# A change to a kernel

A Trainium2 kernel in Tile for eight cores. Each change is traced through the code before it is run; then its result is given, and at the end why.

## The inputs

From the reference program:

~~~python
D_MODEL = 1024
BATCH = 1
SEQ = 512
DEPTH = 2
HEAD_DIM = 64
N_HEADS_A = D_MODEL // (2 * HEAD_DIM)
N_HEADS_B = D_MODEL // (2 * HEAD_DIM)
N_KV_B = N_HEADS_B // 4
N_HEADS_C = D_MODEL // HEAD_DIM
WINDOW_B = 128
DILATION_PAIRS = ((128, 1), (512, 4), (2048, 16))
BLOCK = 128
D_FF = 4 * D_MODEL
EPS = 1e-6
EVEN_IN_WIDTH = 3 * N_HEADS_A * HEAD_DIM + N_HEADS_B * HEAD_DIM + 2 * N_KV_B * HEAD_DIM
EVEN_MIX_WIDTH = (N_HEADS_A + N_HEADS_B) * HEAD_DIM
ODD_IN_WIDTH = 3 * N_HEADS_C * HEAD_DIM + N_HEADS_C
ODD_MIX_WIDTH = N_HEADS_C * HEAD_DIM
kernel_name = "hybrid_dilated_swa_sink_fox_sqrelu"
_drawn_inputs = setup_float32
def setup_float32(seed: int = 0) -> dict:
    key = jax.random.key(0)
    ks = jax.random.split(key, 18)
    n_even = (DEPTH + 1) // 2
    n_odd = DEPTH // 2
    d = D_MODEL
    def nrm(k, shape, fan_in):
        return jax.random.normal(k, shape, jnp.float32) * fan_in ** -0.5
    def gain(k, shape):
        return 1.0 + 0.02 * jax.random.normal(k, shape, jnp.float32)
    return {
        "x": jax.random.normal(ks[0], (BATCH, SEQ, d), jnp.float32),
        "g_mix": gain(ks[1], (DEPTH, d)),
        "g_mlp": gain(ks[2], (DEPTH, d)),
        "w_in_even": nrm(ks[3], (n_even, d, EVEN_IN_WIDTH), d),
        "a_q_gain": gain(ks[4], (n_even, HEAD_DIM)),
        "a_k_gain": gain(ks[5], (n_even, HEAD_DIM)),
        "b_q_gain": gain(ks[6], (n_even, HEAD_DIM)),
        "b_k_gain": gain(ks[7], (n_even, HEAD_DIM)),
        "b_sinks": 0.5 * jax.random.normal(ks[8], (n_even, N_HEADS_B), jnp.float32),
        "w_out_even": nrm(ks[9], (n_even, EVEN_MIX_WIDTH, d), EVEN_MIX_WIDTH),
        "w_in_odd": nrm(ks[10], (n_odd, d, ODD_IN_WIDTH), d),
        "b_forget": jax.random.uniform(ks[11], (n_odd, N_HEADS_C), jnp.float32, 2.0, 6.0),
        "c_q_gain": gain(ks[12], (n_odd, HEAD_DIM)),
        "c_k_gain": gain(ks[13], (n_odd, HEAD_DIM)),
        "w_out_odd": nrm(ks[14], (n_odd, ODD_MIX_WIDTH, d), ODD_MIX_WIDTH),
        "w_up": nrm(ks[15], (DEPTH, d, D_FF), d),
        "w_down": nrm(ks[16], (DEPTH, D_FF, d), D_FF),
    }
def setup_float32(seed=0):
    import zlib
    import numpy as np
    out = dict(_drawn_inputs(seed))
    spreads = {}
    factors = {'g_mix': 4.632,
     'a_q_gain': 8.0,
     'a_k_gain': 8.0,
     'b_q_gain': 8.0,
     'b_k_gain': 8.0,
     'c_q_gain': 8.0,
     'c_k_gain': 8.0,
     'b_sinks': 64.0}
    for name, (base, spread) in spreads.items():
        noise = np.random.default_rng([zlib.crc32(name.encode()), seed]).standard_normal(out[name].shape)
        drawn = base * np.exp(spread * noise) if base else spread * noise
        out[name] = __import__('jax').numpy.asarray(drawn.astype(out[name].dtype))
    for name, factor in factors.items():
        out[name] = (out[name] * factor).astype(out[name].dtype)
    return out
def setup_inputs():
    return {k: jnp.asarray(v).astype(jnp.bfloat16) for k, v in setup_float32(0).items()}
~~~

## The kernel

This version passes the check below.

~~~python
import math
import numpy as np
import ml_dtypes
from concourse import bass, mybir
ALL = ("core_a", "core_b", "hbm")
F32 = mybir.dt.float32
BF = mybir.dt.bfloat16
FP = mybir.dt.float16
FR = mybir.dt.float32r
ALU = mybir.AluOpType
AF = mybir.ActivationFunctionType
EPS = 1e-6
NEG = -1.0e30
BIG = 3.0e38
def input_shard_spec():
    return {
        "g_mlp": (None, ALL),
        "w_out_even": (None, None, ALL),
        "w_out_odd": (None, None, ALL),
        "w_up": (None, None, ALL),
        "w_down": (None, ALL, None),
    }
def _tables():
    p = np.arange(128)[:, None]
    ta = np.full((8, 128, 512), NEG, np.float32)
    tb = np.full((8, 128, 256), NEG, np.float32)
    da = 384 + p - np.arange(512)[None, :]
    db = 128 + p - np.arange(256)[None, :]
    mult = np.zeros(da.shape)
    mult += (da >= 0) & (da <= 128)
    mult += (da >= 0) & (da % 4 == 0) & (da <= 512)
    mult += (da >= 0) & (da % 16 == 0) & (da <= 2048)
    ok = mult > 0
    okb = (db >= 0) & (db < 128)
    slopes = 2.0 ** (-8.0 * np.arange(1, 17) / 16)
    for c in range(8):
        ta[c][ok] = (np.log(np.maximum(mult, 1)) - slopes[8 + c] * da)[ok]
        tb[c][okb] = (-slopes[c] * db)[okb]
    return ta, tb
def _consts():
    c = np.zeros((128, 896), np.float32)
    c[:, 0:128] = np.eye(128)
    c[0:64, 128:192] = 1.0
    c[64:128, 192:256] = 1.0
    q, k = np.arange(128)[:, None], np.arange(128)[None, :]
    c[:, 256:384] = np.where(k > q, NEG, 0.0)
    c[:, 384:512] = np.where(q <= k, 1.0, 0.0)
    c[:, 512:896] = 1.0
    return c.astype(ml_dtypes.bfloat16)
def kernel(tc, ins, outs):
    nc = tc.nc
    out = outs[0]
    ta_np, tb_np = _tables()
    ta_d = nc.inline_tensor(ta_np, name="tab_a")
    tb_d = nc.inline_tensor(tb_np, name="tab_b")
    cst_d = nc.inline_tensor(_consts(), name="cst")
    G = [list(range(8))]
    with tc.sbuf_pool(name="sb", bufs=1) as sb, tc.psum_pool(name="ps", bufs=1) as ps:
        def T(shape, dt, name):
            return sb.tile(shape, dt, name=name)
        def W(shape, dt, tag, bufs):
            return sb.tile(shape, dt, name=tag, tag=tag, bufs=bufs)
        def mm():
            return ps.tile([128, 512], F32, name="mm", tag="mm", bufs=3)
        def sc():
            return ps.tile([128, 512], F32, name="sc", tag="sc", bufs=3)
        def tp(dt=BF):
            return ps.tile([128, 8, 128], dt, name="sc", tag="sc", bufs=3)
        def sm():
            return ps.tile([128, 512], F32, name="sm", tag="sm", bufs=2)
        x = ins["x"][0]
        xt = W([128, 4, 1024], BF, "big", 1)
        cst = T([128, 896], BF, "cst")
        rows = T([16, 128], BF, "rows")
        nc.sync.dma_start(out=rows[0:8, :], in_=ins["g_mix"][0].rearrange("(a b) -> a b", a=8))
        nc.scalar.dma_start(out=cst[:, 0:256], in_=cst_d[:, 0:256])
        for t in range(2):
            nc.scalar.dma_start(out=xt[:, t, :], in_=x[t * 128:(t + 1) * 128, :])
        nc.scalar.preload_act_table_set("natural_log_exp_and_others")
        pid = nc.sync.partition_id()
        ident = cst[:, 0:128]
        bdones = cst[:, 128:256]
        maskneg = cst[:, 256:384]
        trione = cst[:, 384:896]
        w0 = W([128, 8, 384], BF, "win", 1)
        we = ins["w_in_even"][0].rearrange("(kt p) n -> p kt n", p=128)
        kv = nc.s_assert_within(pid >> 2, 0, 1, skip_runtime_bounds_check_because="the core index is below 8")
        def load_w0(*sl):
            for lo, off in sl:
                nc.sync.dma_start(out=w0[:, :, lo:lo + 64], in_=we[:, :, bass.ds(off, 64)])
        load_w0((0, pid * 64), (64, pid * 64 + 1536), (128, pid * 64 + 512), (192, kv * 64 + 2048))
        for t in range(2, 4):
            nc.sync.dma_start(out=xt[:, t, :], in_=x[t * 128:(t + 1) * 128, :])
        load_w0((256, pid * 64 + 1024), (320, kv * 64 + 2176))
        rows2 = T([16, 128], BF, "rows2")
        nc.gpsimd.dma_start(out=rows2[0:2, :], in_=ins["g_mlp"][:, :])
        for r, (a, b) in enumerate((("a_q_gain", "b_q_gain"), ("a_k_gain", "b_k_gain"))):
            nc.gpsimd.dma_start(out=rows2[3 + r:4 + r, 0:64], in_=ins[a][:, :])
            nc.gpsimd.dma_start(out=rows2[3 + r:4 + r, 64:128], in_=ins[b][:, :])
        for r, a in enumerate(("c_q_gain", "c_k_gain")):
            nc.gpsimd.dma_start(out=rows2[5 + r:6 + r, :].rearrange("a (o n) -> a o n", o=2), in_=ins[a][:, :].rearrange("a (o n) -> a o n", o=1).to_broadcast([1, 2, 64]))
        TA = T([128, 512], F32, "TA")
        TB = T([128, 256], F32, "TB")
        sinkr = T([128, 1], BF, "sinkr")
        nc.sync.dma_start(out=rows2[2:3, :], in_=ins["g_mix"][1:2, bass.ds(pid * 128, 128)])
        nc.sync.dma_start(out=sinkr[:], in_=ins["b_sinks"][:, bass.ds(pid, 1)].partition_broadcast(128).rearrange("p a b -> p (a b)"))
        nc.sync.dma_start(out=TA[:], in_=ta_d[bass.ds(pid, 1)].rearrange("a p k -> (a p) k"))
        nc.sync.dma_start(out=TB[:], in_=tb_d[bass.ds(pid, 1)].rearrange("a p k -> (a p) k"))
        xc = T([128, 4, 128], BF, "xc")
        nc.sync.dma_start(out=xc[:], in_=x[:, bass.ds(pid * 128, 128)].rearrange("(t p) d -> p t d", p=128))
        wo0 = T([128, 8, 128], BF, "wo0")
        woe = ins["w_out_even"][0]
        for i in range(2):
            nc.sync.dma_start(out=wo0[i * 64:(i + 1) * 64], in_=woe[i * 512:(i + 1) * 512, :].rearrange("(r p) n -> p r n", p=64))
        wu, wd = [], []
        def load_mlp(l):
            u = T([128, 8, 512], BF, "wu0") if l == 0 else W([128, 8, 512], BF, "big", 1)
            d = T([128, 4, 1024], BF, "wd0") if l == 0 else W([128, 4, 1024], BF, "big2", 1)
            wu.append(u)
            wd.append(d)
            us_, ds_ = ins["w_up"][l].rearrange("(kt p) n -> p kt n", p=128), ins["w_down"][l].rearrange("(kt p) n -> p kt n", p=128)
            nu, nd = (8, 1) if l == 0 else (2, 1)
            return [(u[:, i:i + nu, :], us_[:, i:i + nu, :]) for i in range(0, 8, nu)] + \
                [(d[:, i:i + nd, :], ds_[:, i:i + nd, :]) for i in range(0, 4, nd)]
        later = []
        def feed(ap):
            if later:
                dst, src = later.pop(0)
                nc.gpsimd.tensor_copy(dst[:, 0, 0:1], ap)
                nc.sync.dma_start(out=dst, in_=src)
        first = load_mlp(0)
        nc.sync.dma_start(out=first[0][0], in_=first[0][1])
        nc.sync.dma_start(out=cst[:, 256:896], in_=cst_d[:, 256:896])
        epsb = T([128, 1], F32, "epsb")
        nc.vector.memset(epsb[:], EPS)
        eps2b = T([128, 1], F32, "eps2b")
        nc.vector.memset(eps2b[:], EPS * EPS)
        eps8 = T([8, 128], BF, "eps8")
        nc.vector.memset(eps8[:], EPS * 64.0 / 1024.0)
        wz = T([128, 256], BF, "wz")
        nc.vector.memset(wz[:], 0.0)
        onesc = T([128, 1], BF, "onesc")
        nc.vector.memset(onesc[:], 1.0)
        ones8 = T([8, 128], F32, "ones8")
        nc.vector.memset(ones8[:], 1.0)
        NH, HT = 2, 256
        yall = [[T([128, 8, HT], FP, f"yall{l}{h}") for h in range(NH)] for l in range(2)]
        x1all = [[T([128, 8, HT], BF, f"x1all{l}{h}") for h in range(NH)] for l in range(2)]
        prt = [[T([128, 8, HT], BF, f"prt{l}{h}") for h in range(NH - l)] for l in range(2)]
        ss1 = [[T([8, HT], F32, f"ss1_{l}{h}") for h in range(NH)] for l in range(2)]
        x2all = [T([128, 8, HT], FP, f"x2all{h}") for h in range(NH)]
        ss2 = [T([8, HT], F32, f"ss2_{h}") for h in range(NH)]
        oall = T([128, 2, 8, 128], BF, "oall")
        prc = [T([128, 8, 128], BF, f"prc{c}") for c in range(2)]
        oac = [T([128, 8, 128], BF, f"oac{c}") for c in range(2)]
        shared = [t[:] for t in (*yall[0], *yall[1], *x1all[0], *x1all[1], *prt[0], *prt[1],
                                 *ss1[0], *ss1[1], *x2all, *ss2, oall, *prc, *oac)]
        with tc.collective(replica_groups=G, shared_outs=shared, sems=len(shared)) as cc:
            sems = iter(cc.sems)
            def bcast(dst, src, **kw):
                s = next(sems)
                inc = cc.remote_dma_broadcast_einops(dst[:], src[:], remote_sem=s, **kw)
                cc.wait_inc(s, inc, acquire=[dst[:]])
            wh = T([128, 8, 384], FP, "wh")
            wl = T([128, 8, 256], FP, "wl")
            gc = T([128, 16], F32, "gc")
            gsm = T([128, 3, 8], F32, "gsm")
            gt = T([128, 2, 8], F32, "gt")
            gq = T([128, 2], F32, "gq")
            nsink = T([128, 1], F32, "nsink")
            bdr = T([128, 128], FR, "bdr")
            ident16 = T([128, 128], FP, "ident16")
            xres = [T([128, HT], F32, f"xres{h}") for h in range(NH)]
            xg = [T([128, HT], F32, f"xg{h}") for h in range(NH)]
            def gains_first():
                gp = tp()
                nc.tensor.transpose(gp[:, 0, 0:8], rows[0:8, :], ident[0:8, 0:8])
                nc.vector.tensor_copy(gsm[:, 2, :], gp[:, 0, 0:8])
                nc.vector.tensor_scalar(gt[:, 0, :], gsm[:, 2, :], 2097153.0, None, ALU.mult)
                nc.vector.tensor_tensor(gt[:, 1, :], gt[:, 0, :], gsm[:, 2, :], ALU.subtract)
                nc.vector.tensor_tensor(gsm[:, 0, :], gt[:, 0, :], gt[:, 1, :], ALU.subtract)
                nc.vector.tensor_tensor(gsm[:, 1, :], gsm[:, 2, :], gsm[:, 0, :], ALU.subtract)
            def fold():
                for m in range(2):
                    for kt in range(8):
                        cs = slice(m * 128, m * 128 + 128)
                        nc.vector.tensor_scalar(wh[:, kt, cs], w0[:, kt, cs], gsm[:, 0, kt:kt + 1], None, ALU.mult)
                        if kt == 7:
                            nc.vector.tensor_scalar(wl[:, kt, cs], w0[:, kt, cs], gsm[:, 1, kt:kt + 1], None, ALU.mult)
                        elif kt >= 5:
                            nc.gpsimd.tensor_scalar(wl[:, kt, cs], w0[:, kt, cs], gsm[:, 1, kt:kt + 1], None, ALU.mult)
                        else:
                            nc.scalar.activation(wl[:, kt, cs], w0[:, kt, cs], AF.Copy, scale=gsm[:, 1, kt:kt + 1])
                for kt in range(8):
                    last = nc.vector.tensor_scalar(wh[:, kt, 256:384], w0[:, kt, 256:384], gsm[:, 2, kt:kt + 1], None, ALU.mult)
                return last
            def gains_rest():
                gp = tp()
                nc.tensor.transpose(gp[:, 0, 0:7], rows2[0:7, :], ident[0:7, 0:7])
                nc.vector.tensor_copy(gc[:, 8:15], gp[:, 0, 0:7])
                nc.vector.tensor_scalar(gq[:], gc[:, 11:15:2], 0.125, None, ALU.mult)
                nc.vector.tensor_scalar(nsink[:], sinkr[:], -1.0, None, ALU.mult)
            def residual(h):
                r = tp()
                for i in range(2):
                    nc.tensor.transpose(r[:, i, :], xc[:, 2 * h + i, :], ident)
                nc.vector.tensor_copy(xres[h][:], r[:, 0:2, :])
                nc.scalar.activation(xg[h][:], xres[h][:], AF.Copy, scale=gc[:, 8:9])
            qT = [T([128, 512], (F32, FP)[l], f"qT{l}") for l in range(2)]
            kT = [T([128, 512], (F32, FP)[l], f"kT{l}") for l in range(2)]
            V = [T([128, 4, 128], FP, f"V{l}") for l in range(2)]
            rst0 = [T([128, 2], F32, f"rst{h}") for h in range(NH)]
            e0 = [T([128, 2], BF, f"e0{h}") for h in range(NH)]
            ncum = T([128, 2, 512], F32, "ncum")
            lhi = T([128, 4, 2], BF, "lhi")
            llo = T([128, 4, 2], BF, "llo")
            xT0w = W([128, 4, 1024], BF, "big2", 1)
            xT0 = [xT0w[:, 2 * h:2 * h + 2, :].rearrange("p a (k t) -> p (a k) t", t=HT) for h in range(NH)]
            marks = {}
            def prep_t(h):
                for g in range(2):
                    p = tp()
                    for i in range(2):
                        for k in range(4):
                            nc.tensor.transpose(p[:, 2 * k + i, :], xt[:, 2 * h + i, (4 * g + k) * 128:(4 * g + k + 1) * 128], ident)
                        yield
                    dst = xT0[h][:, 4 * g:4 * g + 4, :]
                    src = p[:].rearrange("p (k i) t -> p k (i t)", k=4)
                    if g == 0 or h == 1:
                        nc.vector.tensor_copy(dst, src)
                    else:
                        nc.scalar.copy(dst, src)
            def prep_s(h):
                ssx = T([128, 2], F32, f"ssx{h}")
                for i in range(2):
                    t = 2 * h + i
                    junk = W([128, 8, HT], BF, "snd", 2)[:, 0:4, :].rearrange("p a b -> p (a b)")
                    if i == 1:
                        nc.scalar.activation(junk, xt[:, t, :], AF.Square, accum_out=ssx[:, i:i + 1])
                    else:
                        nc.vector.tensor_tensor_reduce(junk, xt[:, t, :], xt[:, t, :], 1.0, 0.0, ALU.mult, ALU.add, ssx[:, i:i + 1])
                nc.vector.tensor_scalar(e0[h][:], ssx[:], EPS / 16.0, 64.0 * EPS * EPS, ALU.mult, ALU.add)
                nc.scalar.activation(rst0[h][:], ssx[:], AF.Ln, bias=epsb[:], scale=1.0 / 1024)
                nc.scalar.activation(rst0[h][:], rst0[h][:], AF.Exp, scale=-0.5)
            def qkv(l, h, xT, w):
                nv = 128 if l == 0 else 130
                qk = [mm(), mm()]
                vv = mm()
                sq = W([128, 512], FR, "sq", 2)
                rs = W([128, 512], F32, "rs", 2)
                hs = slice(2 * h, 2 * h + 2)
                v3 = vv[:, 0:2 * nv].rearrange("p (i n) -> p i n", i=2)
                if l == 1:
                    sb8 = T([8, HT], BF, f"sb8{h}")
                    rv = T([128, 2], F32, f"rv{h}")
                    nc.gpsimd.tensor_copy(sb8[:], ss2[h][:])
                def proj(m):
                    n = 0
                    for pi, wp in enumerate(w):
                        for kt in range(8):
                            nc.tensor.matmul(qk[m][:, 0:HT], wp[:, kt, m * 128:(m + 1) * 128], xT[:, kt, :],
                                             start=kt == 0 and pi == 0, stop=kt == 7 and pi == len(w) - 1)
                            n += 1
                            if n % 4 == 0:
                                yield
                    nc.scalar.activation(sq[:, m * HT:(m + 1) * HT], qk[m][:, 0:HT], AF.Square)
                def vals():
                    for i in range(2):
                        for kt in range(8):
                            nc.tensor.matmul(vv[:, i * nv:(i + 1) * nv], xT[:, kt, i * 128:(i + 1) * 128], w[0][:, kt, 256:256 + nv], start=kt == 0, stop=kt == 7)
                        yield
                    if l == 0:
                        for i in range(2):
                            nc.vector.tensor_scalar(V[0][:, 2 * h + i, :], v3[:, i, :], rst0[h][:, i:i + 1], None, ALU.mult)
                def norm(m):
                    ms = sm()
                    cs = slice(m * HT, (m + 1) * HT)
                    nc.tensor.matmul(ms[:, 0:HT], bdr[:], sq[:, cs], start=True, stop=False)
                    if l == 0:
                        for i in range(2):
                            nc.tensor.matmul(ms[:, i * 128:(i + 1) * 128], e0[h][:, i:i + 1].to_broadcast([128, 128]), ident, start=False, stop=i == 1)
                    else:
                        nc.tensor.matmul(ms[:, 0:HT], eps8[:], sb8[:], start=False, stop=True)
                    nc.scalar.activation(rs[:, cs], ms[:, 0:HT], AF.Ln, bias=eps2b[:] if l == 1 else 0.0, scale=1.0 / 64)
                    marks[l, h, m] = nc.scalar.activation(rs[:, cs], rs[:, cs], AF.Exp, scale=-0.5)
                    if m == 0:
                        nc.vector.scalar_tensor_tensor(qT[l][:, h * HT:(h + 1) * HT], qk[0][:, 0:HT], gq[:, l:l + 1], rs[:, 0:HT], ALU.mult, ALU.mult)
                    else:
                        nc.vector.scalar_tensor_tensor(kT[l][:, h * HT:(h + 1) * HT], qk[1][:, 0:HT], gc[:, 12 + 2 * l:13 + 2 * l], rs[:, HT:512], ALU.mult, ALU.mult)
                def gate_rs():
                    rp = sm()
                    for i in range(2):
                        nc.tensor.matmul(rp[:, i:i + 1], ss2[h][:, i * 128:(i + 1) * 128], ones8[:, 0:1], start=True, stop=True)
                    nc.scalar.activation(rv[:], rp[:, 0:2], AF.Ln, bias=epsb[:], scale=1.0 / 1024)
                    nc.scalar.activation(rv[:], rv[:], AF.Exp, scale=-0.5)
                def gate_vals():
                    z = T([128, 2, 2], F32, f"z{h}")
                    for i in range(2):
                        nc.vector.scalar_tensor_tensor(z[:, i, :], v3[:, i, 128:130], rv[:, i:i + 1], bfr[:], ALU.mult, ALU.add)
                    az = T([128, 2, 2], F32, f"az{h}")
                    nc.scalar.activation(az[:], z[:], AF.Abs)
                    nc.scalar.activation(az[:], az[:], AF.Exp, scale=-1.0)
                    nc.scalar.activation(az[:], az[:], AF.Ln, bias=1.0)
                    lf = T([128, 2, 2], F32, f"lf{h}")
                    nc.vector.scalar_tensor_tensor(lf[:], z[:], 0.0, az[:], ALU.min, ALU.subtract)
                    nc.vector.tensor_copy(lhi[:, hs, :], lf[:])
                    nc.vector.tensor_tensor(llo[:, hs, :], lf[:], lhi[:, hs, :], ALU.subtract)
                    for i in range(2):
                        nc.vector.tensor_scalar(V[1][:, 2 * h + i, :], v3[:, i, 0:128], rv[:, i:i + 1], None, ALU.mult)
                def cumsum():
                    for hd in range(2):
                        cp = sc()
                        lo = h * HT
                        for j in range(2):
                            src = trione[:, 0:HT - j * 128]
                            for part in (lhi, llo):
                                nc.tensor.matmul(cp[:, j * 128:HT], part[:, 2 * h + j, hd:hd + 1].to_broadcast([128, 128]), src,
                                                 start=j == 0 and part is lhi, stop=j == 1 and part is llo)
                        if h == 0:
                            nc.scalar.mul(ncum[:, hd, 0:HT], cp[:, 0:HT], -1.0)
                        else:
                            nc.vector.tensor_scalar(ncum[:, hd, lo:lo + HT], cp[:, 0:HT], -1.0, ncum[:, hd, lo - 1:lo], ALU.mult, ALU.add)
                        yield
                if l == 0:
                    yield from proj(0)
                    yield from proj(1)
                    norm(0)
                    vg = vals()
                    next(vg)
                    yield
                    norm(1)
                    yield from vg
                else:
                    if h == 0:
                        gate_rs()
                    yield from vals()
                    if h == 1:
                        gate_rs()
                    gate_vals()
                    yield from proj(0)
                    pk = proj(1)
                    next(pk)
                    norm(0)
                    yield
                    yield from pk
                    yield from cumsum()
                    norm(1)
                    yield
            ybf = [[T([128, HT], FP, f"ybf{l}{h}") for h in range(NH)] for l in range(2)]
            def softmax(l, t, hd, n, s, bias, sink):
                nm = f"{l}{t}{hd}"
                S = W([128, 520], F32, "S", 3)
                neg = T([128, 1], F32, "neg" + nm)
                P = W([128, 520], FP, "P", 4)
                den = T([128, 1], F32, "den" + nm)
                if sink:
                    nc.gpsimd.tensor_copy(S[:, n:n + 1], nsink[:])
                nc.vector.tensor_tensor_reduce(S[:, 0:n], s[:, 0:n], bias, -1.0, nsink[:] if sink else BIG, ALU.add, ALU.min, neg[:])
                ne = n + (1 if sink else 0)
                nc.scalar.activation(P[:, 0:ne], S[:, 0:ne], AF.Exp, bias=neg[:], scale=-1.0, accum_out=den[:])
                nc.vector.reciprocal(den[:], den[:])
                nc.vector.tensor_scalar(P[:, 0:n], P[:, 0:n], den[:], None, ALU.mult)
                return P
            def attn(l, h):
                yp = sm()
                blocks = []
                for i in range(2):
                    t = 2 * h + i
                    ts = slice(t * 128, (t + 1) * 128)
                    for hd in range(2):
                        j0 = max(t - 1, 0) if (l == 0 and hd == 1) else 0
                        n = (t + 1 - j0) * 128
                        ph = slice(hd * 64, hd * 64 + 64)
                        s = sc()
                        nc.tensor.matmul(s[:, 0:n], qT[l][ph, ts], kT[l][ph, j0 * 128:(t + 1) * 128], start=True, stop=l == 0)
                        if l == 1:
                            nc.tensor.matmul(s[:, n - 128:n], ident, maskneg, start=False, stop=True)
                            bias = ncum[:, hd, 0:n]
                        elif hd == 0:
                            bias = TA[:, (3 - t) * 128:512]
                        else:
                            bias = TB[:, 256 - n:256]
                        P = softmax(l, t, hd, n, s, bias, l == 0 and hd == 1)
                        blocks.append((i, hd, j0, n // 128, P))
                        yield
                prev = None
                def pv():
                    i, hd, j0, nb, PT = prev
                    ph = slice(hd * 64, hd * 64 + 64)
                    for b in range(nb):
                        nc.tensor.matmul(yp[ph, i * 128:(i + 1) * 128], V[l][:, j0 + b, ph], PT[:, b, :], start=b == 0, stop=b == nb - 1)
                for bi, (i, hd, j0, nb, P) in enumerate(blocks):
                    PT = W([128, 4, 128], FP, "PT", 4)
                    p = tp(FP)
                    for b in range(nb):
                        nc.tensor.transpose(p[:, b, :], P[:, b * 128:(b + 1) * 128], ident16[:])
                    if bi % 2 == 0:
                        nc.vector.tensor_copy(PT[:, 0:nb, :], p[:, 0:nb, :])
                    else:
                        nc.scalar.copy(PT[:, 0:nb, :], p[:, 0:nb, :])
                    yield
                    if prev is not None:
                        pv()
                    prev = (i, hd, j0, nb, PT)
                yield
                pv()
                nc.vector.tensor_copy(ybf[l][h][:], yp[:, 0:HT])
                bcast(yall[l][h], ybf[l][h], repeat="R p f -> S p R f")
                yield
            x1 = [[T([128, HT], F32, f"x1_{l}{h}") for h in range(NH)] for l in range(2)]
            r2 = [[T([128, HT], F32, f"r2_{l}{h}") for h in range(NH)] for l in range(2)]
            def stats(src, dst, ny=2):
                s2 = W([128, HT], BF, "s2", 2)
                nc.scalar.activation(s2[:], src[:], AF.Square)
                for _ in range(ny):
                    yield
                sp = sm()
                nc.tensor.matmul(sp[0:1, 0:HT], onesc[:], s2[:], start=True, stop=True)
                sr = W([1, HT], F32, "sr", 2)
                nc.scalar.copy(sr[:], sp[0:1, 0:HT])
                bcast(dst, sr, repeat="R p f -> S (R p) f")
                yield
            def outproj(l, h):
                op = sc()
                for r in range(8):
                    nc.tensor.matmul(op[:, 0:HT], wo[l][:, r, :], yall[l][h][:, r, :], start=r == 0, stop=r == 7)
                pay = T([128, HT], BF, f"pay{l}{h}")
                nc.vector.scalar_tensor_tensor(pay[:], op[:, 0:HT], gc[:, 8 + l:9 + l], xg[h][:], ALU.mult, ALU.add)
                bcast(x1all[l][h], pay, repeat="R p f -> S p R f")
                nc.vector.tensor_tensor(x1[l][h][:], op[:, 0:HT], xres[h][:], ALU.add)
                yield from stats(x1[l][h], ss1[l][h], 4)
            def rstd2(l, h):
                sp = sm()
                nc.tensor.matmul(sp[:, 0:HT], ones8[:], ss1[l][h][:], start=True, stop=True)
                nc.scalar.activation(r2[l][h][:], sp[:, 0:HT], AF.Ln, bias=epsb[:], scale=1.0 / 1024)
                nc.scalar.activation(r2[l][h][:], r2[l][h][:], AF.Exp, scale=-1.0)
            def mlp_up(l, h, us):
                for mp in range(2):
                    u = mm()
                    for m in range(2):
                        for kt in range(8):
                            mi = 2 * mp + m
                            nc.tensor.matmul(u[:, m * HT:(m + 1) * HT], wu[l][:, kt, mi * 128:(mi + 1) * 128], x1all[l][h][:, kt, :], start=kt == 0, stop=kt == 7)
                            if kt % 4 == 3:
                                yield
                    ur = W([128, 512], FP, "ur", 2)
                    nc.scalar.activation(ur[:], u[:], AF.Relu)
                    nc.vector.tensor_tensor(us[:, 2 * mp:2 * mp + 2, :].rearrange("p a b -> p (a b)"), ur[:], ur[:], ALU.mult)
                    feed(ur[:, 0:1])
            def mlp(l, h):
                us = W([128, 4, HT], BF, "us", 2)
                yield from mlp_up(l, h, us)
                snd = W([128, 8, HT], BF, "snd", 2)
                for mp in range(4):
                    if mp == 2:
                        rstd2(l, h)
                    d = mm()
                    for m in range(2):
                        mi = 2 * mp + m
                        for kt in range(4):
                            nc.tensor.matmul(d[:, m * HT:(m + 1) * HT], wd[l][:, kt, mi * 128:(mi + 1) * 128], us[:, kt, :], start=kt == 0, stop=kt == 3)
                        yield
                    dst = snd[:, 2 * mp:2 * mp + 2, :].rearrange("p a b -> p (a b)")
                    if mp % 2 == 0:
                        nc.vector.tensor_copy(dst, d[:])
                    else:
                        nc.scalar.copy(dst, d[:])
                    if mp < 3:
                        feed(dst[:, 0:1])
                bcast(prt[l][h], snd, rearrange="R p S f -> S p R f")
            def mlp_last():
                us = W([128, 4, HT], BF, "us", 2)
                yield from mlp_up(1, 1, us)
                for c in range(2):
                    if c == 1:
                        rstd2(1, 1)
                    snd = W([128, 8, HT], BF, "snd", 2)
                    for q in range(2):
                        d = mm()
                        for m in range(4):
                            mi = 4 * q + m
                            for kt in range(4):
                                nc.tensor.matmul(d[:, m * 128:(m + 1) * 128], wd[1][:, kt, mi * 128:(mi + 1) * 128], us[:, kt, c * 128:(c + 1) * 128], start=kt == 0, stop=kt == 3)
                            if m % 2:
                                yield
                        dst = snd[:, 2 * q:2 * q + 2, :].rearrange("p a b -> p (a b)")
                        nc.vector.tensor_copy(dst[:, 0:256], d[:, 0:256])
                        nc.scalar.copy(dst[:, 256:512], d[:, 256:512])
                    bcast(prc[c], snd[:, 0:4, :].rearrange("p a (b f) -> p (a b) f", f=128), rearrange="R p S f -> S p R f")
            def fin_last(c):
                sp = sm()
                for r in range(8):
                    nc.tensor.matmul(sp[:, 0:128], ident, prc[c][:, r, :], start=r == 0, stop=r == 7)
                cs = slice(c * 128, (c + 1) * 128)
                tmp = W([128, HT], F32, "tmp", 2)
                nc.vector.tensor_tensor(tmp[:, 0:128], sp[:, 0:128], r2[1][1][:, cs], ALU.mult)
                ob = T([128, 128], BF, f"obc{c}")
                nc.vector.tensor_tensor(ob[:], tmp[:, 0:128], x1[1][1][:, cs], ALU.add)
                yield
                p = tp()
                nc.tensor.transpose(p[:, 0, :], ob[:], ident)
                ot = T([128, 128], BF, f"otc{c}")
                nc.vector.tensor_copy(ot[:], p[:, 0, :])
                bcast(oac[c], ot, repeat="R p f -> S p R f")
                nc.sync.dma_start(out=out[0, HT + c * 128:HT + (c + 1) * 128, :], in_=oac[c][:].rearrange("p r f -> p (r f)"))
                yield
            def fin(l, h):
                if l == 0:
                    x1g = W([128, HT], F32, "x1g", 1)
                    nc.scalar.activation(x1g[:], x1[0][h][:], AF.Copy, scale=gc[:, 10:11])
                    r2g = W([128, HT], F32, "r2g", 1)
                    nc.scalar.activation(r2g[:], r2[0][h][:], AF.Copy, scale=gc[:, 10:11])
                sp = sm()
                for r in range(8):
                    nc.tensor.matmul(sp[:, 0:HT], ident, prt[l][h][:, r, :], start=r == 0, stop=r == 7)
                tmp = W([128, HT], F32, "tmp", 2)
                if l == 0:
                    nc.vector.tensor_tensor(tmp[:], sp[:, 0:HT], r2g[:], ALU.mult)
                    pay = T([128, HT], FP, f"pay2{h}")
                    nc.vector.tensor_tensor(pay[:], tmp[:], x1g[:], ALU.add)
                    bcast(x2all[h], pay, repeat="R p f -> S p R f")
                    tmp2 = W([128, HT], F32, "tmp", 2)
                    nc.vector.tensor_tensor(tmp2[:], sp[:, 0:HT], r2[0][h][:], ALU.mult)
                    nc.vector.tensor_tensor(xres[h][:], tmp2[:], x1[0][h][:], ALU.add)
                    nc.scalar.activation(xg[h][:], xres[h][:], AF.Copy, scale=gc[:, 9:10])
                    yield from stats(xres[h], ss2[h], 5)
                    return
                nc.vector.tensor_tensor(tmp[:], sp[:, 0:HT], r2[l][h][:], ALU.mult)
                ob = T([128, HT], BF, f"ob{h}")
                nc.vector.tensor_tensor(ob[:], tmp[:], x1[1][h][:], ALU.add)
                yield
                yield
                p = tp()
                for i in range(2):
                    nc.tensor.transpose(p[:, i, :], ob[:, i * 128:(i + 1) * 128], ident)
                ot = T([128, 2, 128], BF, f"ot{h}")
                nc.vector.tensor_copy(ot[:], p[:, 0:2, :])
                bcast(oall, ot, repeat="R p t f -> S p t R f")
                nc.sync.dma_start(out=out[0, h * HT:(h + 1) * HT, :].rearrange("(t p) d -> p t d", p=128),
                                  in_=oall[:].rearrange("p t r f -> p t (r f)"))
            w1 = W([128, 8, 386], BF, "win", 1)
            wodd = ins["w_in_odd"][0].rearrange("(kt p) n -> p kt n", p=128)
            bfr = T([128, 2], BF, "bfr")
            wo1 = T([128, 8, 128], BF, "wo1")
            wo = [wo0, wo1]
            def run(g, n=10 ** 6):
                for _ in range(n):
                    if next(g, True):
                        return
            def weave(main, bg, n=1):
                for _ in main:
                    run(bg, n)
            def chain(*gs):
                for g in gs:
                    yield from g
            def each(f, *a):
                f(*a)
                yield
            def warm(n, pool=sm):
                p = pool()
                for _ in range(n):
                    nc.tensor.matmul(p[:, 0:256], wz[:, 0:128], wz[:], start=True, stop=True)
            with tc.manual_schedule(engines={mybir.EngineType.PE}):
                warm(8)
                gains_first()
                prep_s(0)
                warm(4)
                run(prep_t(0))
                nc.vector.tensor_copy(bdr[:], bdones)
                nc.vector.tensor_copy(ident16[:], ident)
                fold()
                for s in range(3):
                    nc.sync.dma_start(out=w1[:, :, s * 128:(s + 1) * 128], in_=wodd[:, :, bass.ds(pid * 128 + s * 1024, 128)])
                nc.sync.dma_start(out=w1[:, :, 384:386], in_=wodd[:, :, bass.ds(pid * 2 + 3072, 2)])
                last = nc.sync.dma_start(out=bfr[:], in_=ins["b_forget"][:, bass.ds(pid * 2, 2)].partition_broadcast(128).rearrange("p a b -> p (a b)"))
                g = qkv(0, 0, xT0[0], [wh, wl])
                run(g, 4)
                run(prep_t(1))
                run(g, 4)
                gains_rest()
                run(g)
                with tc.issue_after(marks[0, 0, 1].ins):
                    prep_s(1)
                residual(0)
                bg = qkv(0, 1, xT0[1], [wh, wl])
                run(bg, 2)
                a0 = attn(0, 0)
                run(a0, 3)
                run(bg, 1)
                run(a0, 1)
                run(bg, 1)
                run(a0, 1)
                run(bg, 1)
                run(a0, 2)
                run(bg, 1)
                run(a0, 1)
                run(bg, 1)
                run(a0)
                for dst, src in first[1:]:
                    nc.gpsimd.tensor_copy(dst[:, 0, 0:1], ybf[0][0][:, 0:1])
                    nc.sync.dma_start(out=dst, in_=src)
                run(bg)
                woo = ins["w_out_odd"][0].rearrange("(kt p) n -> p kt n", p=128)
                later.extend([(wo1[:, i:i + 4, :], woo[:, i:i + 4, :]) for i in (0, 4)] + load_mlp(1))
                a1 = attn(0, 1)
                run(a1, 2)
                o0 = outproj(0, 0)
                run(o0, 1)
                run(a1, 2)
                run(a1, 2)
                m0 = mlp(0, 0)
                run(a1, 2)
                run(m0, 1)
                run(a1)
                run(m0, 1)
                run(o0)
                residual(1)
                run(m0, 6)
                weave(outproj(0, 1), m0)
                run(m0)
                m1 = mlp(0, 1)
                run(m1, 8)
                weave(fin(0, 0), m1)
                run(m1)
                g = qkv(1, 0, x2all[0], [w1])
                run(g)
                f = fin(0, 1)
                run(f, 1)
                warm(2, mm)
                a0 = attn(1, 0)
                run(a0, 4)
                run(f)
                warm(3, mm)
                run(a0)
                bg = qkv(1, 1, x2all[1], [w1])
                run(bg, 6)
                o0 = outproj(1, 0)
                run(bg, 1)
                run(o0, 1)
                run(bg)
                a1 = attn(1, 1)
                warm(4, mm)
                run(a1, 4)
                m0 = mlp(1, 0)
                run(m0, 2)
                run(a1, 2)
                run(m0, 1)
                run(a1, 2)
                run(m0, 1)
                run(a1)
                run(o0)
                run(m0, 4)
                weave(outproj(1, 1), m0)
                run(m0)
                m1 = mlp_last()
                run(m1, 8)
                weave(fin(1, 0), m1)
                run(m1, 3)
                weave(chain(each(run, m1, 2), fin_last(0)), m1)
                run(m1)
                warm(12)
                run(fin_last(1))
~~~

## The check

Each version is built for the chip and then run in the instruction-level simulator with its race detector on. The run must end, and the outputs must be finite and agree with the reference within bounds. A version can fail by a data race, a semaphore race, a deadlock, NaN or inf, wrong values, a read of memory that it has not written, or a refusal by the build. The simulator fills memory that was never written with NaN and refuses most reads of bytes that still belong to an earlier tile. Tile gives a tile its slot at its first write; tiles of one tag take their slots in the order in which the code first writes them, while other ready work may be reordered; a deadlock over slots is found when the kernel is built.

## Change 1, to the kernel above

~~~diff
--- before.py
+++ after.py
@@ -298,18 +298,18 @@
                     for i in range(2):
                         nc.vector.scalar_tensor_tensor(z[:, i, :], v3[:, i, 128:130], rv[:, i:i + 1], bfr[:], ALU.mult, ALU.add)
                     az = T([128, 2, 2], F32, f"az{h}")
-                    nc.scalar.activation(az[:], z[:], AF.Abs)
-                    nc.scalar.activation(az[:], az[:], AF.Exp, scale=-1.0)
+                    nc.vector.scalar_tensor_tensor(az[:], z[:], -1.0, z[:], ALU.mult, ALU.min)
+                    nc.scalar.activation(az[:], az[:], AF.Exp)
                     nc.scalar.activation(az[:], az[:], AF.Ln, bias=1.0)
                     lf = T([128, 2, 2], F32, f"lf{h}")
+                    nc.vector.scalar_tensor_tensor(lhi[:, hs, :], z[:], 0.0, az[:], ALU.min, ALU.subtract)
                     nc.vector.scalar_tensor_tensor(lf[:], z[:], 0.0, az[:], ALU.min, ALU.subtract)
-                    nc.vector.tensor_copy(lhi[:, hs, :], lf[:])
                     nc.vector.tensor_tensor(llo[:, hs, :], lf[:], lhi[:, hs, :], ALU.subtract)
                     for i in range(2):
                         nc.vector.tensor_scalar(V[1][:, 2 * h + i, :], v3[:, i, 0:128], rv[:, i:i + 1], None, ALU.mult)
                 def cumsum():
                     for hd in range(2):
-                        cp = sc()
+                        cp = mm()
                         lo = h * HT
                         for j in range(2):
                             src = trione[:, 0:HT - j * 128]
@@ -331,21 +331,21 @@
                     norm(1)
                     yield from vg
                 else:
-                    if h == 0:
-                        gate_rs()
-                    yield from vals()
-                    if h == 1:
-                        gate_rs()
-                    gate_vals()
                     yield from proj(0)
                     pk = proj(1)
                     next(pk)
                     norm(0)
                     yield
                     yield from pk
+                    gate_rs()
+                    vg = vals()
+                    next(vg)
+                    yield
+                    norm(1)
+                    yield from vg
+                    gate_vals()
+                    yield
                     yield from cumsum()
-                    norm(1)
-                    yield
             ybf = [[T([128, HT], FP, f"ybf{l}{h}") for h in range(NH)] for l in range(2)]
             def softmax(l, t, hd, n, s, bias, sink):
                 nm = f"{l}{t}{hd}"
@@ -523,7 +523,7 @@
                     nc.vector.tensor_tensor(tmp2[:], sp[:, 0:HT], r2[0][h][:], ALU.mult)
                     nc.vector.tensor_tensor(xres[h][:], tmp2[:], x1[0][h][:], ALU.add)
                     nc.scalar.activation(xg[h][:], xres[h][:], AF.Copy, scale=gc[:, 9:10])
-                    yield from stats(xres[h], ss2[h], 5)
+                    yield from stats(xres[h], ss2[h], 4)
                     return
                 nc.vector.tensor_tensor(tmp[:], sp[:, 0:HT], r2[l][h][:], ALU.mult)
                 ob = T([128, HT], BF, f"ob{h}")
@@ -623,24 +623,29 @@
                 weave(fin(0, 0), m1)
                 run(m1)
                 g = qkv(1, 0, x2all[0], [w1])
-                run(g)
+                run(g, 7)
                 f = fin(0, 1)
                 run(f, 1)
+                a0 = attn(1, 0)
+                run(a0, 3)
+                run(g)
+                run(a0, 1)
+                run(f)
                 warm(2, mm)
-                a0 = attn(1, 0)
-                run(a0, 4)
-                run(f)
-                warm(3, mm)
+                for _ in range(4):
+                    run(a0, 1)
+                    warm(2, mm)
                 run(a0)
                 bg = qkv(1, 1, x2all[1], [w1])
-                run(bg, 6)
+                run(bg, 5)
                 o0 = outproj(1, 0)
-                run(bg, 1)
+                run(bg, 2)
                 run(o0, 1)
+                a1 = attn(1, 1)
+                warm(2, sc)
+                run(a1, 3)
                 run(bg)
-                a1 = attn(1, 1)
-                warm(4, mm)
-                run(a1, 4)
+                run(a1, 1)
                 m0 = mlp(1, 0)
                 run(m0, 2)
                 run(a1, 2)
~~~

### Trace

1. The diff, hunk by hunk.
- Gate arithmetic: `az` becomes min(-z, z) on VectorE, Exp loses its scale, and `lhi` is written straight from `z` and `az` instead of being copied from `lf`.
- `cumsum`: `cp` moves from PSUM tag `sc` (3 slots) to tag `mm` (3 slots).
- `qkv` for `l == 1`: the order becomes proj(0), proj(1), norm(0), gate_rs, vals, norm(1), gate_vals, a new `yield`, then cumsum.
- `fin`: `stats(xres[h], ss2[h], 4)` has one yield fewer.
- Driver: `run(g)` becomes `run(g, 7)`, three steps of `attn(1, 0)` come before the rest of `g`, and warms move. For `h = 1`, `run(bg, 5)` and `run(bg, 2)` come before three steps of `attn(1, 1)`.

2. Gate arithmetic. Does `scalar_tensor_tensor(az[:], z[:], -1.0, z[:], ALU.mult, ALU.min)` equal -|z|? It computes (z * -1) min z, which is -|z|. Exp then gives exp(-|z|) and Ln with bias 1.0 gives the softplus term, the same as before. Every operand is an SBUF tile of shape [128, 2, 2] in F32. Both inputs are `z`, so both start in the same quadrant.

3. Is `lhi` still the bf16 rounding of `lf`? The same expression is written once to BF `lhi[:, hs, :]` and once to F32 `lf`, and `llo` is `lf` minus `lhi`, so the pair still sums to `lf`. Both instructions read `z` and `az`, which are written above them. The values stay right.

4. `cp = mm()`. Could the tag run out of slots? First writes on `mm` within one `qkv(1, h)` come in the order qk[0] (proj 0), qk[1] (proj 1), vv (vals), cp for hd 0, cp for hd 1.
- The fourth tile takes qk[0]'s slot. Its last readers are the Square in proj(0) and `scalar_tensor_tensor(qT...)` in norm(0), both issued earlier.
- The fifth takes qk[1]'s slot, last read in norm(1), which now stands before cumsum.
- vv is last read in gate_vals.

No cycle arises inside the generator.

5. Where do the yields of `qkv(1, 0, ...)` fall? `w` is `[w1]`, so proj has 8 matmuls and yields at n = 4 and n = 8.
- Yields 1 and 2: proj(0).
- Third resume: Square of proj(0), `next(pk)` (four matmuls, its yield swallowed), `norm(0)`, then yield 3.
- Yield 4: `yield from pk`, at n = 8.
- Fifth resume: Square of proj(1), `gate_rs()`, `next(vg)` (i = 0, yield swallowed), then yield 5.
- Sixth resume: `norm(1)`, then vals with i = 1, yield 6.
- Seventh resume: vals ends, `gate_vals()`, then the new bare yield, number 7.
- Yields 8 and 9: cumsum hd 0 and hd 1.

`run` calls `next(g, True)` n times, and a bare yield returns None, which is false. So `run(g, 7)` makes exactly seven resumes and stops at the yield after `gate_vals()`. `cumsum` has not begun.

6. What does `run(a0, 3)` read before the later `run(g)`? In `attn(1, 0)` the first resume has i = 0, hd = 0, t = 0, j0 = 0 and n = 128. It writes `s` with two matmuls, sets `bias = ncum[:, hd, 0:n]`, and calls `softmax` before its yield. Inside, `nc.vector.tensor_tensor_reduce(S[:, 0:n], s[:, 0:n], bias, ...)` reads `ncum[:, 0, 0:128]`. The second resume reads `ncum[:, 1, 0:128]`, and the third (i = 1, hd = 0, n = 256) reads `ncum[:, 0, 0:256]`.

7. Who writes `ncum` before that? A search of the printed kernel finds two writers, both in cumsum: `nc.scalar.mul(ncum[:, hd, 0:HT], cp[:, 0:HT], -1.0)` for h = 0, and the VectorE `tensor_scalar` for h = 1. There is no memset, no DMA and no layer 0 use, because layer 0 takes `TA` and `TB`. The h = 0 writes are traced by the `run(g)` after `run(a0, 3)`. In the old driver a full `run(g)` preceded `attn(1, 0)`.

8. Could Tile's dependency tracking reorder the accesses and save them? Dependencies follow the traced access history. A read traced before the write gives the later write a write-after-read wait; it does not make the read wait for the write. `ncum` also gets its slot at its first write, which here comes after three reads. So blocks (0,0), (0,1) and (1,0) of `attn(1, 0)` add bytes that nothing has written. `ncum` has its own name and no tag shared with another tile, so no earlier tile supplies finite contents.

9. Does the same happen for h = 1? `run(bg, 5)` and `run(bg, 2)` make seven resumes, so cumsum for h = 1 is again pending. `run(a1, 3)` has t = 2, n = 384 for both heads, then t = 3, hd = 0, n = 512. These read `ncum` columns 256 and above, while the h = 0 trip wrote only columns 0 to 255. The rest of `bg`, which writes 256:512, runs after. This is the same fault a second time, met later.

10. Remaining places. Norm(1) before gate_vals: `qT`, `kT` and `V[1]` are all written by resume 7, so the score matmuls in `attn` have their inputs. `sb8` copies `ss2[h]` at the start of `qkv`. For h = 0 `weave(fin(0, 0), m1)` has finished and filled `ss2[0]`; for h = 1 `run(f)` still precedes `bg`. The stats yield count only moves positions in the trace, since `weave(fin(0, 0), m1)` drains it for h = 0 and `run(f)` for h = 1. `warm(2, sc)` takes a released `sc` slot and has no reader. Those moves close.

11. Which failure is met first? The gate rewrite and the `mm` tag move hold. The first `tensor_tensor_reduce` of `attn(1, 0)` takes `ncum` before any instruction has written it, on every schedule, because the read waits for no write and cumsum's later write waits for that read. The memory holds the simulator's NaN fill or has no slot yet, so the likely report is a read of unwritten memory. A NaN met on the way is the alternative label for the same fault. No hang or race would precede it. The forecast is a read of never-written memory at `ncum`.

Verdict before the run: it reads memory that it has not written, or goes out of bounds (chance of passing: 3 in 100).

### Result

The version read memory that it had not written, or went out of bounds.

~~~text
concourse.bass_interp.WorkerFailure: Worker process crashed during simulation: 1 (exit code 1), 2 (exit code 1), 3 (exit code 1), 4 (exit code 1), 5 (exit code 1), 6 (exit code 1), 7 (exit code 1), 8 (exit code 1)
Worker 1 raised RuntimeError: Attempt to read data for sbuf tensor ncum_205 (id: 71) accessed memory that's uninitialized
(The other workers' errors are in this exception's `raised`, and on stderr.)
~~~

## Trying a fix

Steps 6 and 7 found it: `ncum_205` in the message is the `ncum` that `run(a0, 3)` reads before `cumsum` writes it. Each head's `cumsum` trip must precede that head's first score block; step 9's `run(a1, 3)` needs the same. Reordering the driver keeps the interleaving.

~~~diff
--- before.py
+++ after.py
@@ -628,7 +628,8 @@
                 run(f, 1)
                 a0 = attn(1, 0)
+                run(g, 1)
+                run(a0, 1)
+                run(g)
                 run(a0, 3)
-                run(g)
-                run(a0, 1)
                 run(f)
                 warm(2, mm)
@@ -644,7 +645,8 @@
                 a1 = attn(1, 1)
                 warm(2, sc)
+                run(bg, 1)
+                run(a1, 1)
+                run(bg)
                 run(a1, 3)
-                run(bg)
-                run(a1, 1)
                 m0 = mlp(1, 0)
                 run(m0, 2)
~~~

The eighth resume writes head 0 of `ncum`, which the first block reads; the drain writes head 1 before the second block. Both halves then read only written columns. Totals stay at four score blocks each. The `cp` tiles use `mm` and the scores use `sc`, with earlier readers already traced, so a slot deadlock is unlikely. A hidden fault in the moved gate work is the remaining risk; a pass is likely. Chance of passing: 91 in 100.

The patched version passed the check.

By the diff, both driver groups now trace each head's `ncum` write before that head's first softmax, for h = 0 and h = 1, and the run met no unwritten read; the patched version was not run on a chip. The patch cures the fault. It gives up three blocks ahead of `cumsum`; one block still stands between its two trips. A full drain before `attn` would also do, with less interleaving. Neither hunk was tested alone.

## Why change 1 failed

The rule comes from the code's trace order: Tile derives dependencies from access history, so a read traced before a write does not wait for that write. Before the change, a full `run(g)` preceded `attn(1, 0)` and a full `run(bg)` preceded `attn(1, 1)`, which protected these reads. A chip would be harmed too: by the code the bias would be whatever SBUF held, giving wrong attention weights (not run).

The trace in hindsight. Steps 5 to 7 decided it. The result settles step 11's doubt: the program was built, no deadlock was found, and the report was the unwritten read itself rather than a later NaN. The second site, in step 9, was not reached by the failing run. The patched version mends both sites and passed, so the gate rewrite, the reordered `qkv` and the `cp` tiles on `mm` also held within the check, as steps 2 to 4 and 10 expected.

To carry over. When a driver that steps generators by count is changed, recount the yields and check, for each read, that the writes of the bytes it takes are traced before it, since Tile orders a read only after writes already traced. An earlier write to other columns of the same tile, as at h = 1, is not enough.
